# A change to a kernel

A Trainium2 kernel in raw Bass. Each change is traced through the code before it is run; then its result is given, and at the end why.

## The inputs

From the reference program:

~~~python
D_MODEL = 1024
BATCH = 1
SEQ = 1024
DEPTH = 1
SSM_GROUP = 16
SSM_GROUPS = 32
SSM_WIDTH = SSM_GROUP * SSM_GROUPS
SSM_STATE = 64
HEAD_DIM = 64
HEADS_PER_GROUP = 8
ATTN_PATTERNS = ((128, 1), (512, 4), (2048, 16))
N_ATTN_GROUPS = 3
ATTN_WIDTH = HEADS_PER_GROUP * HEAD_DIM
QKV_WIDTH = N_ATTN_GROUPS * ATTN_WIDTH
QBLK = 128
IN_WIDTH = SSM_WIDTH + 3 * QKV_WIDTH + 2 * D_MODEL
SPLIT_POINTS = (SSM_WIDTH, SSM_WIDTH + QKV_WIDTH, SSM_WIDTH + 2 * QKV_WIDTH,
                SSM_WIDTH + 3 * QKV_WIDTH, SSM_WIDTH + 3 * QKV_WIDTH + D_MODEL)
N_EXPERTS = 64
TOP_K = 8
N_EXPERT_GROUPS = 8
TOPK_GROUPS = 4
EXPERT_HIDDEN = 256
SHARED_HIDDEN = 256
ROUTED_SCALE = 2.5
DISPATCH_BLK = 128
LN_EPS = 1e-5
DEEPNORM_ALPHA = (2 * DEPTH) ** 0.25
DEEPNORM_BETA = (8 * DEPTH) ** -0.25
kernel_name = "s5_dilated_attn_gated_moe_deepnorm"
~~~

The reference program's inputs, by name, type and shape:

~~~text
x: float32 [1, 1024, 1024]
w_in: float32 [1, 1024, 7168]
b_in: float32 [1, 7168]
ssm_lam_re: float32 [1, 32, 64]
ssm_lam_im: float32 [1, 32, 64]
ssm_log_dt: float32 [1, 32]
ssm_b_re: float32 [1, 32, 64, 16]
ssm_b_im: float32 [1, 32, 64, 16]
ssm_c_re: float32 [1, 32, 16, 64]
ssm_c_im: float32 [1, 32, 16, 64]
ssm_d: float32 [1, 32, 16]
w_glu: float32 [1, 512, 512]
w_br_ssm: float32 [1, 512, 1024]
w_br_attn: float32 [1, 512, 1024]
w_out: float32 [1, 1024, 1024]
ln1_g: float32 [1, 1024]
ln1_b: float32 [1, 1024]
router_w: float32 [1, 1024, 64]
router_bias: float32 [1, 64]
exp_w_gate: float32 [1, 64, 1024, 256]
exp_w_up: float32 [1, 64, 1024, 256]
exp_w_down: float32 [1, 64, 256, 1024]
sh_w_gate: float32 [1, 1024, 256]
sh_w_up: float32 [1, 1024, 256]
sh_w_down: float32 [1, 256, 1024]
ln2_g: float32 [1, 1024]
ln2_b: float32 [1, 1024]
~~~

## The kernel

This version passes the check below. Parts that the changes do not touch are left out, as marked.

~~~python
from contextlib import ExitStack
import numpy as np
import concourse.bass as bass
from concourse import mybir
F32 = mybir.dt.float32
F32R = mybir.dt.float32r
BF16 = mybir.dt.bfloat16
FP16 = mybir.dt.float16
I32 = mybir.dt.int32
ALU = mybir.AluOpType
ACT = mybir.ActivationFunctionType
AX = mybir.AxisListType
P = 128
D = 1024
L = 1024
KD = D // P
NT = L // P
SSM_W, SSM_C, SSM_G, SSM_N = 512, 16, 32, 64
PAIRS = SSM_G // 2
# ... lines 20 to 22 left out
NG, NH, DH = 3, 8, 64
HP = NH // 2
QKV = NG * NH * DH
IN_W = SSM_W + 3 * QKV + 2 * D
C_Q, C_K, C_V, C_GS, C_GA = SSM_W, SSM_W + QKV, SSM_W + 2 * QKV, SSM_W + 3 * QKV, SSM_W + 3 * QKV + D
NB_COL = IN_W // P
ROW = DH + 2
NE, EH = 64, 256
TOPK = 8
CAP = 160
REST = CAP - P
NEG = -1.0e30
# ... lines 35 to 37 left out
class Chain:
    def __init__(self, eng, sem):
        self.eng, self.sem, self.base, self.n = eng, sem, 0, 0
# ... lines 41 to 43 left out
    def sync(self):
        self.eng.wait_ge(self.sem, self.base + self.n)
    def do(self, ins):
        self(ins)
        self.sync()
    def loop(self, i, per_turn):
        self.before, self.n, self.per_turn = self.base + self.n, 0, per_turn
        self.base = self.before + i * per_turn
    def end_loop(self, turns):
        assert self.n == self.per_turn, (self.n, self.per_turn)
        self.base, self.n = self.before + turns * self.per_turn, 0
def mm3(eng, out, lh, ll, rh, rl, first, last):
    eng.matmul(out, lh, rh, start=first, stop=False, skip_group_check=True)
    eng.matmul(out, lh, rl, start=False, stop=False, skip_group_check=True)
    return eng.matmul(out, ll, rh, start=False, stop=last, skip_group_check=True)
# ... lines 59 to 66 left out
    def sb(self, name, shape, dt=F32):
        return self.stack.enter_context(self.nc.sbuf_tensor(name, shape, dt))
    def ps(self, name, shape, dt=F32):
        return self.stack.enter_context(self.nc.psum_tensor(name, shape, dt))
    def sem(self, name):
        self.sems.append(self.nc.alloc_semaphore(name))
        return self.sems[-1]
# ... lines 74 to 80 stand in the diff
    c["ready"] = m.sem("const_ready")
# ... lines 82 to 90 stand in the diff
        ch.sync()
        ch.do(pool.tensor_scalar(odd, odd, 0.5, 0.0, ALU.mult, ALU.add))
# ... lines 93 to 108 stand in the diff
    return c, write
def s5_parameters(pool, sem, t, out):
    ch = Chain(pool, sem)
# ... lines 112 to 191 left out
def mixer_input(nc, m, cst, io, xT_hi, xT_lo, keep, scr):
    with ExitStack() as stack:
# ... lines 194 to 197 left out
        WR = 4
# ... lines 199 to 202 left out
        u_tok = keep["u_tok"]
# ... lines 204 to 215 left out
        par = {n: a.sb("s5_" + n, [P, PAIRS, w]) for n, w in
# ... lines 217 to 242 left out
        ut_kept, stored, kd_ready = a.sem("s5_ut_kept"), a.sem("mi_stored"), a.sem("kd_ready")
        ident = cst["ident"]
        x_d = io["x"][0].rearrange("(p s) d -> p s d", s=NT)
        w_d = io["w_in"][0].rearrange("(q k) n -> q k n", k=KD)
        b_row = io["b_in"]
        TURNS = SSM_G // 4
# ... lines 249 to 267 left out
        def s5_outputs(dve, ch, step):
# ... lines 269 to 272 left out
            part, step = divmod(step, 3)
# ... lines 274 to 283 left out
        with nc.Block() as block:
# ... lines 285 to 384 left out
            def _(act):
# ... lines 386 to 404 left out
                for j in range(3):
                    act.activation(lam_raw[:, j, :], ps_x[:, 3, 32 * j:32 * j + PAIRS], ACT.Copy).then_inc(lam_copied, 1)
                for n in range(2 * NT):
                    act.wait_ge(x_turned, n + 1)
                    s, h = n // 2, n % 2
                    act.activation(xT_hi[:, 4 * h:4 * h + 4, s:L:NT],
                                   ps_x[:, n % 4, :].rearrange("p (k t) -> p k t", k=4), ACT.Copy).then_inc(x_hi_made, 1)
# ... lines 412 to 415 left out
                for j in range(4):
                    act.activation(c_col[:, j // 2, 8 * (j % 2):8 * (j % 2) + 8, :],
                                   ps_x[:, 2, P * j:P * j + P].rearrange("p (a c) -> p a c", c=SSM_C), ACT.Copy).then_inc(p_copied, 1)
                for n in range(WR, 2 * KD):
                    split_hi(act, n)
                with act.Fori(0, TURNS) as it:
# ... lines 422 to 424 left out
                    act.activation(ut_stage[:, :, :], ps_ut, ACT.Copy).then_inc(copied_u, 1)
                    act.activation(wt_stage[:, :, :, :], ps_wt, ACT.Copy).then_inc(copied_w, 1)
                    act.wait_ge(k_done, it + 1)
                    act.activation(k_resp[:, bass.ds(4 * it, 4), :], ps_k[0:SSM_C, :, :], ACT.Copy).then_inc(k_copied, 1)
            @block.vector
            def _(dve):
                ch = Chain(dve, dve_ch)
                def split_lo(n):
                    dve.wait_ge(w_hi_made, n + 1)
                    dve.tensor_tensor(w_lo[:, n % WR, :], w_raw[:, n % KD, :], w_hi[:, n % WR, :].bitcast(F32),
                                      ALU.subtract).then_inc(w_lo_made, 1)
                for n in range(2 * NT):
                    dve.wait_ge(x_hi_made, n + 1)
                    s, h = n // 2, n % 2
                    dve.tensor_tensor(xT_lo[:, 4 * h:4 * h + 4, s:L:NT], ps_x[:, n % 4, :].rearrange("p (k t) -> p k t", k=4),
                                      xT_hi[:, 4 * h:4 * h + 4, s:L:NT].bitcast(F32), ALU.subtract).then_inc(x_lo_made, 1)
# ... lines 441 to 465 left out
                def stage(it, first=False):
# ... lines 467 to 480 left out
                    for g in range(4):
                        for part in range(2):
                            rows = slice(64 * (g % 2), 64 * (g % 2) + 64)
# ... lines 484 to 488 left out
                    dve.tensor_tensor(w_stage[:, :, 0, :], w_prod[:, 0, :, :], w_prod[:, 1, :, :], ALU.subtract)
                    dve.tensor_tensor(w_stage[:, :, 1, :], w_prod[:, 2, :, :], w_prod[:, 3, :, :], ALU.add).then_inc(staged, 1)
                def keep_states(it):
                    dve.wait_ge(v_done, it + 1)
                    dve.tensor_copy(keep["states"][:, :, bass.ds(2 * it, 2), 1:NCH + 1],
                                    ps_v.rearrange("p a r k -> p r a k")).then_inc(v_copied, 1)
                stage(0, first=True)
                with dve.Fori(0, TURNS - 1) as it:
# ... lines 497 to 499 left out
                ch.end_loop(TURNS - 1)
                keep_states(TURNS - 1)
                dve.wait_ge(k_copied, TURNS)
                eye = ident[0:SSM_C, 0:SSM_C].unsqueeze(1).broadcast_to((SSM_C, SSM_G, SSM_C))
                ch.do(dve.tensor_tensor(d_row[:, :, :], d_row[:, :, :], eye, ALU.mult))
                dve.tensor_tensor(k_resp[:, :, 0:SSM_C], k_resp[:, :, 0:SSM_C], d_row[:, :, :],
                                  ALU.add).then_inc(kd_ready, 1)
# ... lines 507 to 569 stand in the diff
                dst = rows.rearrange("(b p) c -> p b c", p=P)[:, 4 * half:4 * half + 4, cols]
            elif g == 1:
                dst = rows.rearrange("(b p r) c -> b p r c", b=2, r=4)[half, :, :, cols]
# ... lines 573 to 739 stand in the diff
                    sp.wait_ge(v_evac, 8 * g + 4)
# ... lines 741 to 749 stand in the diff
                    pe_project(pe, step, 0)
                for g in range(NG):
# ... lines 752 to 760 stand in the diff
                            for blk in range(NBLK):
                                if half and k == 0 and blk % 2 == 0:
                                    pe.wait_ge(v_evac, 8 * g + blk // 2 + 1)
                                lhs = [tokens(x[:, k, :], g, blk) for x in (xT_hi, xT_lo)]
                                ins = mm3(pe, ps_st[:, blk // 2, 256 * (blk % 2):256 * (blk % 2) + 256], lhs[0], lhs[1],
# ... lines 766 to 778 stand in the diff
                    act.dma_start(bias_v[:, :], b_d[:, C_V + 512 * g:C_V + 512 * g + 512].broadcast_to((P, 512))).then_inc(ld_bv, 16)
                    for n in range(2 * KD * g, 2 * KD * (g + 1)):
                        act.wait_ge(ld_vw, 16 * (n // KD + 1))
# ... lines 782 to 798 stand in the diff
                            dve.wait_ge(vw_hi_made, n + 1)
                            dve.tensor_tensor(w_lo[:, n % WR, :], w_raw[:, n % KD, :], w_hi[:, n % WR, :].bitcast(F32),
                                              ALU.subtract).then_inc(vw_lo_made, 1)
                        dve.wait_ge(vw_used, 2 * KD * g + KD * (half + 1))
                        dve.wait_ge(ld_bv, 16 * (g + 1))
                        bias = bias_v[:, 256 * half:256 * half + 256].unsqueeze(1).broadcast_to((P, 2, 256))
# ... lines 805 to 813 stand in the diff
                ch.do(pool.memset(st[:, :, 0:1], 0.0))
                with pool.Fori(2, NCH + 1) as k:
                    ch.loop(k - 2, 4)
                    now = lambda lo, hi: st[:, lo:hi, bass.ds(k, 1)]
                    before = st[:, :, bass.ds(k - 1, 1)].rearrange("p a o -> p (a o)").unsqueeze(1).broadcast_to((P, 2, 2 * PAIRS))
                    col = lambda j, lo, hi: scan_prod[:, j, lo:hi].unsqueeze(2)
                    ch.do(pool.tensor_tensor(scan_prod[:, :, :], fac[:, :, :], before, ALU.mult))
# ... lines 821 to 824 left out
def branch_outputs(nc, m, cst, io, keep, scr, ya_hi, ya_lo, y_tok):
    with ExitStack() as stack:
# ... lines 827 to 830 left out
        att = a.sb("att_in", [P, NB, NG, NH * ROW])
        wts = a.sb("att_wts", [P, 2, 4, NG, NH])
# ... lines 833 to 843 left out
        ident = cst["ident"]
        att_d = scr["att"].rearrange("g (p s) c -> p s g c", s=NT)
        ut, st = keep["ut_all"], keep["states"]
        TURNS = SSM_G // 4
        with nc.Block() as block:
# ... lines 849 to 867 left out
            def _(pe):
# ... lines 869 to 876 left out
                for it in range(TURNS):
                    if it % (TURNS // 2) == 0:
                        pe.wait_ge(ld_c[2 * it // TURNS], 16 * 2)
                        pe.wait_ge(ld_k[2 * it // TURNS], 16 * T)
                    if it >= 2:
                        pe.wait_ge(y_evac, it - 1)
                    for j in range(4):
                        g = 4 * it + j
                        pair, rows = g // 2, slice(64 * (g % 2), 64 * (g % 2) + 64)
# ... lines 886 to 896 left out
            def _(act):
                for s in range(NT + 2):
                    if s < NT:
# ... lines 900 to 902 left out
                        act.activation(wts[:, s % 2, 1, :, :], wts[:, s % 2, 0, :, :], ACT.Exp, scale=-1.0).then_inc(exp_ready, 1)
# ... lines 904 to 911 left out
                    if s >= 2:
                        n = s - 2
                        act.wait_ge(ya_turned, n + 1)
                        act.activation(ya_hi[:, :, n:L:NT], ps_a[:, n % 2, :].rearrange("p (c t) -> p c t", c=4), ACT.Copy).then_inc(ya_hi_made, 1)
# ... lines 916 to 966 left out
def gated_ssm(nc, m, cst, io, y_tok, y_T, y_hi, y_lo):
    with ExitStack() as stack:
# ... lines 969 to 978 left out
        ident = cst["ident"]
# ... lines 980 to 1040 left out
def merge(nc, m, cst, io, xT_hi, xT_lo, y2, ya, keep, merged):
    with ExitStack() as stack:
        a = Memory(nc, stack)
        NAMES = ("gs", "ga", "bs", "ba")
        KS = (KD, KD, 4, 4)
# ... lines 1046 to 1049 left out
        hi = [a.sb(f"m_{n}_hi", [P, k, P], F32R) for n, k in zip(NAMES, KS)]
        lo = [a.sb(f"m_{n}_lo", [P, k, P], F32R) for n, k in zip(NAMES, KS)]
        bias = a.sb("m_bias", [P, 2])
# ... lines 1053 to 1058 left out
        bias_ready, sig_made, prod_made, out_made = a.sem("m_bias_ready"), [a.sem("m_sig0"), a.sem("m_sig1")], a.sem("m_prod_made"), a.sem("m_out")
# ... lines 1060 to 1064 left out
        half = lambda h: slice(512 * h, 512 * h + 512)
# ... lines 1066 to 1073 left out
        def turns(eng, turn):
            with eng.Fori(0, KD - 1) as j:
                turn(eng, j, True)
            turn(eng, KD - 1, False)
        def pe_turn(pe, j, more):
            for w in range(4):
                pe.wait_ge(lo_made[w], j + 1)
                pe.wait_ge(sig_made[w] if w < 2 else (prod_made, out_made)[w - 2], 2 * j)
                for h in range(2):
                    for k in range(KS[w]):
                        ins = mm3(pe, ps[:, w, h, :], hi[w][:, k, :], lo[w][:, k, :],
                                  rhs[w][0][:, k, half(h)], rhs[w][1][:, k, half(h)], k == 0, k == KS[w] - 1)
                    ins.then_inc(done[w], 1)
        def act_turn(act, j, more):
            act.wait_ge(bias_ready, j + 1)
            for w in range(4):
                if w < 2:
                    for h in range(2):
                        act.wait_ge(done[w], 2 * j + h + 1)
                        act.wait_ge(prod_made if w == 0 else added, 2 * j if w == 0 else j)
                        act.activation(sig[:, w, half(h)], ps[:, w, h, :], ACT.Sigmoid, bias=bias[:, w:w + 1]).then_inc(sig_made[w], 1)
                if more:
                    act.wait_ge(done[w], 2 * j + 2)
                    split_hi(act, w, j + 2)
        def dve_turn(dve, j, more):
            for w in range(2):
                if more:
                    split_lo(dve, w, j + 2)
            whole = merged[:, bass.ds(j, 1), :].rearrange("p o t -> p (o t)")
            out = lambda h: merged[:, bass.ds(j, 1), half(h)].rearrange("p o t -> p (o t)")
            for h in range(2):
                dve.wait_ge(done[2], 2 * j + h + 1)
                dve.wait_ge(sig_made[0], 2 * j + h + 1)
                dve.tensor_tensor(out(h), ps[:, 2, h, :], sig[:, 0, half(h)], ALU.mult).then_inc(prod_made, 1)
            if more:
                split_lo(dve, 2, j + 2)
            for h in range(2):
                dve.wait_ge(done[3], 2 * j + h + 1)
                dve.wait_ge(sig_made[1], 2 * j + h + 1)
                dve.tensor_tensor(sig[:, 1, half(h)], ps[:, 3, h, :], sig[:, 1, half(h)], ALU.mult).then_inc(out_made, 1)
            dve.wait_ge(out_made, 2 * j + 2)
            dve.wait_ge(prod_made, 2 * j + 2)
            dve.tensor_tensor(whole, whole, sig[:, 1, :], ALU.add).then_inc(added, 1)
            if more:
                split_lo(dve, 3, j + 2)
# ... lines 1119 to 1148 left out
                    pool.tensor_copy(bias[:, 0:1], keep["bias_T"][:, bass.ds(C_GS // P + j, 1)])
                    pool.tensor_copy(bias[:, 1:2], keep["bias_T"][:, bass.ds(C_GA // P + j, 1)]).then_inc(bias_ready, 1)
class LayerNorm:
    def __init__(self, a, name, rows):
        self.rows = rows
        self.stats, self.agg = a.sb(name + "_stats", [P, NT, 2, 6]), a.sb(name + "_agg", [P, NT, 8])
        self.gain, self.shift = a.sb(name + "_gain", [P, D]), a.sb(name + "_shift", [P, D])
        self.loaded, self.var, self.root, self.scale, self.normal, self.scaled, self.ready = (
            a.sem(f"{name}_{n}") for n in ("loaded", "var", "root", "scale", "normal", "scaled", "ready"))
# ... lines 1158 to 1176 left out
        act.activation(self.rows(s), self.rows(s), ACT.Identity, bias=self.agg[:, s, 5:6], scale=self.agg[:, s, 4:5]).then_inc(self.normal, 1)
# ... lines 1178 to 1183 left out
def output_projection(nc, m, cst, io, merged, scr):
    with ExitStack() as stack:
# ... lines 1186 to 1194 left out
        done, read, stored, dve_sem = (a.sem("wo_" + n) for n in ("done", "read", "stored", "dve_ch"))
        x_d = io["x"][0].rearrange("(p s) d -> p s d", s=NT)
        x1_d = scr["x1"][0:L, 0:D].rearrange("(p s) d -> p s d", s=NT)
        w_d = io["w_out"][0].rearrange("(j p) n -> p j n", p=P)
# ... lines 1199 to 1271 left out
def route_and_share(nc, m, cst, io, scr, tab):
    with ExitStack() as stack:
# ... lines 1274 to 1277 left out
        NAMES = ("gate", "up")
        raw = [a.sb(f"sh_{n}_raw", [P, KD, EH]) for n in NAMES]
        hi = [a.sb(f"sh_{n}_hi", [P, KD, EH], F32R) for n in NAMES]
# ... lines 1281 to 1290 left out
        bias = a.sb("rt_bias", [P, NE])
# ... lines 1292 to 1296 left out
        mask = a.sb("rt_mask", [P, NT, NE], BF16)
# ... lines 1298 to 1328 left out
        ident = cst["ident"]
        d_raw = raw[0][:, :, :].rearrange("p k n -> p (k n)").rearrange("p (c n) -> p c n", c=2)
        with nc.Block() as block:
# ... lines 1332 to 1367 left out
            def _(pool):
# ... lines 1369 to 1382 left out
                ch.do(pool.affine_select(out=low8[:, :, :], in_=low8[:, :, :], compare_op=ALU.is_gt, fill=0.0, base=0,
                                         pattern=[[1, 8], [-1, 8]], channel_multiplier=0))
# ... lines 1385 to 1487 left out
            def _(dve):
# ... lines 1489 to 1520 left out
                G = (P, NT, 8, 8)
# ... lines 1522 to 1591 left out
        hi = [[a.sb(f"w_hi_{j}{w}", [P, 2048], F32R) for w in range(3)] for j in range(2)]
# ... lines 1593 to 1626 left out
        ident = cst["ident"]
# ... lines 1628 to 1680 left out
                def turn(n, j, ahead1, ahead2, pair):
                    keep_indices(j)
                    if ahead1:
                        keep_gate(n + 1, 1 - j, pair + 1 + (1 if j else 0))
                    if ahead2:
                        gather(n + 2, j)
                    hold(y_evac, 4 * n + 4)
                    hold(idx_kept, 2 * n + 2)
                    hold(scattered[1 - j], 32 * (pair + j))
                    for y, ix in ((y_main[j], out_main[j]), (y_rest[j], out_rest[j])):
                        pool.indirect_dma_start(out=scr["acc"][:, :], out_offset=bass.IndirectOffsetOnAxis(ap=ix[:, 0:1], axis=0),
                                                in_=y[:, :], in_offset=None, compute_op=ALU.add).then_inc(scattered[j], 16)
# ... lines 1693 to 1865 left out
                def turn(n, j, ahead1, ahead2):
                    if ahead2:
                        select(n + 2)
                    for g in range(4):
                        if ahead1 and g < 3:
                            split_lo(n + 1, g // 2, 1 - j, g % 2)
                        add_cross(n, g)
                        if g % 2:
                            hidden(n, g // 2)
                    if ahead1:
                        rows_lo(n + 1)
                    if ahead2:
                        dve.wait_ge(idx_kept, 2 * n + 2)
                        indices(n + 2, j)
                    if ahead1:
                        split_lo(n + 1, UP, 1 - j, 1)
                        for piece in range(2):
                            split_lo(n + 1, DOWN, 1 - j, piece)
# ... lines 1884 to 1904 left out
        rows = a.sb("ln2_rows", [P, NT, D])
        norm = LayerNorm(a, "ln2", lambda s: rows[:, s, :])
        ld = [a.sem(f"ld_acc{s}") for s in range(NT)]
        stored, dve_sem = a.sem("ln2_stored"), a.sem("ln2_dve_ch")
# ... lines 1909 to 1953 left out
            keep = {"bias_T": a.sb("bias_T", [P, NB_COL]), "ut_all": merged[:, 0:4, :].rearrange("p a b -> p (a b)")}
# ... lines 1955 to 1975 left out
def kernel(**inputs):
# ... lines 1977 to 1980 left out
    for name, value in inputs.items():
        arr = np.ascontiguousarray(value)
        arrays["in_" + name] = arr
        io[name] = nc.dram_tensor("in_" + name, arr.shape, mybir.dt.from_np(arr.dtype), kind="ExternalInput").ap()
# ... lines 1985 to 1993 left out
~~~

## The check

Each version is built for the chip and then run in the instruction-level simulator with its race detector on. The run must end, and the outputs must be finite and agree with the reference within bounds. A version can fail by a data race, a semaphore race, a deadlock, NaN or inf, wrong values, a read of memory that it has not written, or a refusal by the build. The simulator fills memory that was never written with NaN and refuses most reads of bytes that still belong to an earlier tile.

## Change 1, to the kernel above

~~~diff
--- before.py
+++ after.py
@@ -74,7 +74,6 @@
 def constants(nc, m):
     c = {}
     c["ident"] = m.sb("ident", [P, P])
-    c["identb"] = m.sb("identb", [P, P], BF16)
     c["mask_band"] = m.sb("mask_band", [P, 2 * P], BF16)
     c["mask_pair"] = m.sb("mask_pair", [P, P], BF16)
     parity = m.sb("parity", [P, 2, P])
@@ -82,9 +81,8 @@
     chain_sem = m.sem("const_chain")
     def write(pool):
         ch = Chain(pool, chain_sem)
-        ident, identb, band, pair = (c[n][:, :] for n in ("ident", "identb", "mask_band", "mask_pair"))
-        for t in (ident, identb):
-            ch(pool.memset(t, 0.0))
+        ident, band, pair = (c[n][:, :] for n in ("ident", "mask_band", "mask_pair"))
+        ch(pool.memset(ident, 0.0))
         ch(pool.memset(band, 0.0))
         odd, near = parity[:, 0, :], parity[:, 1, :]
         ch(pool.iota(odd, pattern=[[-1, P]], base=0, channel_multiplier=1, allow_small_or_imprecise_dtypes=True))
@@ -93,16 +91,15 @@
         ch.do(pool.tensor_scalar(near, odd, ROUND, -ROUND, ALU.add, ALU.add))
         ch.do(pool.tensor_tensor(odd, odd, near, ALU.subtract))
         ch.do(pool.tensor_tensor(odd, odd, odd, ALU.mult))
-        ch.do(pool.tensor_scalar(pair, odd, 4.0 * NEG, 0.0, ALU.mult, ALU.add))
-        for t in (ident, identb):
-            ch(pool.affine_select(out=t, in_=t, compare_op=ALU.not_equal, fill=1.0, base=0,
-                                  pattern=[[-1, P]], channel_multiplier=1))
-        ch(pool.affine_select(out=band, in_=band, compare_op=ALU.is_ge, fill=NEG, base=0,
+        ch.do(pool.tensor_scalar(pair, odd, -4.0 * NEG, 0.0, ALU.mult, ALU.add))
+        ch(pool.affine_select(out=ident, in_=ident, compare_op=ALU.not_equal, fill=1.0, base=0,
+                              pattern=[[-1, P]], channel_multiplier=1))
+        ch(pool.affine_select(out=band, in_=band, compare_op=ALU.is_ge, fill=-NEG, base=0,
                               pattern=[[1, 2 * P]], channel_multiplier=-1))
-        ch(pool.affine_select(out=pair, in_=pair, compare_op=ALU.is_ge, fill=NEG, base=0,
+        ch(pool.affine_select(out=pair, in_=pair, compare_op=ALU.is_ge, fill=-NEG, base=0,
                               pattern=[[-1, P]], channel_multiplier=1))
         ch.sync()
-        ch(pool.affine_select(out=band, in_=band, compare_op=ALU.is_ge, fill=NEG, base=P,
+        ch(pool.affine_select(out=band, in_=band, compare_op=ALU.is_ge, fill=-NEG, base=P,
                               pattern=[[-1, 2 * P]], channel_multiplier=1))
         ch.sync()
         pool.sem_inc(c["ready"], 1)
@@ -507,63 +504,92 @@
 def attention(nc, m, cst, io, xT_hi, xT_lo, keep, scr):
     with ExitStack() as stack:
         a = Memory(nc, stack)
-        WR = 4
-        NBLK, NU = 8, 16
+        WR = 3
+        NBLK, NU, TURNS = 8, 16, NG * HP
+        GU = NU * HP
         w_raw = a.sb("v_w_raw", [P, KD, 256])
         w_hi = a.sb("v_w_hi", [P, WR, 256], F32R)
         w_lo = a.sb("v_w_lo", [P, WR, 256], F32R)
         bias_v = a.sb("bias_v", [P, 512])
-        v_cur = a.sb("v_cur", [P, NBLK, 512])
-        qk_raw = [a.sb(n + "_w_raw", [P, KD, P]) for n in "qk"]
+        v_cur = keep["u_tok"]
+        qk_raw = a.sb("qk_w_raw", [P, KD, P])
         qk_hi = [a.sb(n + "_w_hi", [P, KD, P], F32R) for n in "qk"]
         qk_lo = [a.sb(n + "_w_lo", [P, KD, P], F32R) for n in "qk"]
-        nxt = [a.sb(n + "_next", [P, L]) for n in "qk"]
-        cur = [a.sb(n + "_cur", [P, L]) for n in "qk"]
-        probs = a.sb("probs", [P, 2, 256])
-        probs_T = a.sb("probs_T", [P, 2, 256])
+        q_two = [[a.sb(f"q_two_{j}{h2}", [P, L], F32R) for h2 in range(2)] for j in range(2)]
+        k_two = [[a.sb(f"k_two_{j}{h2}", [P, L], F32R) for h2 in range(2)] for j in range(2)]
+        k_low = [[a.sb(f"k_low_{j}{h2}", [P, L], F32R) for h2 in range(2)] for j in range(2)]
+        both = a.sb("probs_both", [P, 4, 256])
+        probs, probs_T = both[:, 0:2, :], both[:, 2:4, :]
+        k_first = both[:, :, :].rearrange("p a (b c) -> p (a b) c", b=2)
         o_stage = a.sb("o_stage", [P, NBLK, 2 * ROW])
         scan_prod = a.sb("scan_prod", [P, 2, 2 * PAIRS])
         ps_st = a.ps("ps_st", [P, 4, 512])
         ps_o = a.ps("ps_o", [P, 2, 512])
         ps_p = a.ps("ps_p", [P, 2, 512])
         ld_vw, ld_bv = a.sem("ld_vw"), a.sem("ld_bv")
-        ld_qk = [a.sem("ld_qw"), a.sem("ld_kw")]
+        ld_qk, ld_k0 = a.sem("ld_qkw"), a.sem("ld_k0w")
         vw_hi_made, vw_lo_made, vw_used, v_evac = a.sem("vw_hi_made"), a.sem("vw_lo_made"), a.sem("vw_used"), a.sem("v_evac")
-        qk_hi_made = [a.sem("qw_hi_made"), a.sem("kw_hi_made")]
-        qk_lo_made = [a.sem("qw_lo_made"), a.sem("kw_lo_made")]
-        proj_done, proj_q_evac, proj_k_evac = a.sem("proj_done"), a.sem("proj_q_evac"), a.sem("proj_k_evac")
-        cur_ready = a.sem("cur_ready")
+        qk_hi_made, qk_lo_made = a.sem("qkw_hi_made"), a.sem("qkw_lo_made")
+        bias_ready, pads_ready = a.sem("q_bias_ready"), a.sem("k_low_pads")
+        proj_done, proj_hi, proj_lo, k_twice = a.sem("proj_done"), a.sem("proj_hi"), a.sem("proj_lo"), a.sem("k_twice")
         s_ready, m_ready, p_ready = a.sem("scores_ready"), a.sem("max_ready"), a.sem("probs_ready")
         t_ready = a.sem("turned_ready")
         tc_even, tc_odd = a.sem("probs_T_even"), a.sem("probs_T_odd")
         o_ready, o_evac = a.sem("o_ready"), a.sem("o_evac")
         stored = [a.sem("o_stored_0"), a.sem("o_stored_1")]
         scan_sem = a.sem("scan_chain")
-        identb, ident = cst["identb"], cst["ident"]
+        ident = cst["ident"]
         w_d = io["w_in"][0].rearrange("(q k) n -> q k n", k=KD)
         b_d = io["b_in"]
+        rows_of = lambda h2: slice(64 * h2, 64 * h2 + 64)
+        LO = 2.0 ** -3
         def has_before(g, blk):
             return (blk > 0, blk >= 4, False)[g]
         def block_before(g, blk):
             return (blk - 1, blk - 4, None)[g]
-        def tokens(rows, g, blk, before=False):
-            n = 2 * P if before else P
+        def tokens(rows, g, blk):
             if g == 0:
-                at = P * blk - (P if before else 0)
-                return rows[:, at:at + n]
+                return rows[:, P * blk:P * blk + P]
             if g == 1:
                 nb, r = divmod(blk, 4)
-                at = 512 * nb + r - (512 if before else 0)
-                return rows[:, at:at + 4 * (n - 1) + 1:4]
+                at = 512 * nb + r
+                return rows[:, at:at + 4 * (P - 1) + 1:4]
             return rows[:, blk:L:8]
-        def unit(u):
-            return u // 2, u % 2
+        def block_cols(g, blk, before=False):
+            at = 256 * (blk % 4) + P * (blk // 4) if g == 1 else P * blk
+            return slice(at - P, at + P) if before else slice(at, at + P)
+        def half_out(t, g, half):
+            if g == 0:
+                return t[:, 512 * half:512 * half + 512]
+            if g == 1:
+                return t.rearrange("p (r n i) -> p n r i", r=4, n=2)[:, half]
+            return t.rearrange("p (b i) -> p b i", b=8)[:, :, 64 * half:64 * half + 64]
+        def half_in(t, g):
+            if g == 0:
+                return t
+            return t.rearrange("p (i r) -> p r i", r=(4, 8)[g - 1])
+        def unit(w):
+            h, u = divmod(w, NU)
+            return h, u // 2, u % 2
+        def width(w):
+            h, blk, h2 = unit(w)
+            return 256 if has_before(h // HP, blk) else P
         def sp_load_v(sp, g, half):
             sp.dma_start(w_raw[:, :, :], w_d[:, :, C_V + 512 * g + 256 * half:C_V + 512 * g + 256 * half + 256]).then_inc(ld_vw, 16)
-        def sp_load_qk(sp, which, h):
-            sp.dma_start(qk_raw[which][:, :, :], w_d[:, :, bass.ds((C_Q, C_K)[which] + P * h, P)]).then_inc(ld_qk[which], 16)
+        def weights_of(n):
+            which, h = n % 2, n // 2
+            return w_d[:, :, (C_Q, C_K)[which] + P * h:(C_Q, C_K)[which] + P * h + P]
+        def sp_load_qk(sp, n):
+            if n == 1:
+                sp.dma_start(k_first, weights_of(1)).then_inc(ld_k0, 16)
+                return
+            if n == 2:
+                sp.wait_ge(qk_lo_made, 1)
+            if n > 2:
+                sp.wait_ge(qk_lo_made, n)
+            sp.dma_start(qk_raw[:, :, :], weights_of(n)).then_inc(ld_qk, 16)
         def sp_store(sp, g, hp, half):
-            cols = bass.ds(2 * ROW * hp, 2 * ROW)
+            cols = slice(2 * ROW * hp, 2 * ROW * hp + 2 * ROW)
             rows = scr["att"][g]
             src = o_stage[:, 4 * half:4 * half + 4, :]
             if g == 0:
@@ -573,167 +599,197 @@
             else:
                 dst = rows.rearrange("(p b) c -> p b c", b=8)[:, 4 * half:4 * half + 4, cols]
             sp.dma_start(dst, src).then_inc(stored[half], 16)
-        def sp_turn(sp, g, hp, h, ahead):
+        def sp_turn(sp, h):
             for half in range(2):
-                if ahead:
-                    which = 1 - half
-                    sp.wait_ge(qk_lo_made[which], h + 2 + half)
-                    sp_load_qk(sp, which, h + 2 + half)
+                n = 2 * h + 4 + half
+                if n < 2 * TURNS:
+                    sp_load_qk(sp, n)
                 sp.wait_ge(o_evac, NU * h + 8 * (half + 1))
                 sp.wait_ge(p_ready, NU * h + 8 * (half + 1))
-                sp_store(sp, g, hp, half)
-        def act_split(act, which, n, first=False):
-            act.wait_ge(ld_qk[which], 16 * n)
-            if not first:
-                act.wait_ge(proj_done, 4 * (n - 1) - (0 if which else 2))
-            act.activation(qk_hi[which][:, :, :], qk_raw[which][:, :, :], ACT.Copy).then_inc(qk_hi_made[which], 1)
-        def dve_split(dve, which, n):
-            dve.wait_ge(qk_hi_made[which], n)
-            dve.tensor_tensor(qk_lo[which][:, :, :], qk_raw[which][:, :, :], qk_hi[which][:, :, :].bitcast(F32),
-                              ALU.subtract).then_inc(qk_lo_made[which], 1)
-        def pe_project(pe, step, h, steps_per=6):
+                sp_store(sp, h // HP, h % HP, half)
+        def raw_of(n):
+            return k_first if n == 1 else qk_raw[:, :, :]
+        def act_split(act, n):
+            which, h = n % 2, n // 2
+            if n == 1:
+                act.wait_ge(ld_k0, 16)
+            else:
+                act.wait_ge(ld_qk, 16 * (n if n else 1))
+                if n > 1 and n < 3:
+                    act.wait_ge(ld_qk, 32)
+            if h:
+                act.wait_ge(proj_done, 4 * (h - 1) + 2 * which + 2)
+            act.activation(qk_hi[which][:, :, :], raw_of(n), ACT.Copy, scale=1.0 if which else -LO).then_inc(qk_hi_made, 1)
+        def dve_split(dve, n):
+            which = n % 2
+            dve.wait_ge(qk_hi_made, n + 1)
+            hi = qk_hi[which][:, :, :].bitcast(F32)
+            if which:
+                ins = dve.tensor_tensor(qk_lo[which][:, :, :], raw_of(n), hi, ALU.subtract)
+            else:
+                ins = dve.scalar_tensor_tensor(out=qk_lo[which][:, :, :], in0=raw_of(n), scalar=-LO, in1=hi, op0=ALU.mult, op1=ALU.subtract)
+            ins.then_inc(qk_lo_made, 1)
+        def pe_project(pe, step, h):
             quarter, part = divmod(step, 4)
             which, half = divmod(quarter, 2)
             if part == 0:
                 if half == 0:
-                    pe.wait_ge(qk_lo_made[which], h + 1)
-                if which == 0:
-                    pe.wait_ge(proj_k_evac, 2 * h)
-                else:
-                    pe.wait_ge(proj_q_evac, 2 * h + half + 1)
+                    pe.wait_ge(qk_lo_made, 2 * h + which + 1)
+                if 4 * h + quarter >= 2:
+                    pe.wait_ge(proj_lo, 2 * (4 * h + quarter - 1))
             for k in (2 * part, 2 * part + 1):
-                ins = mm3(pe, ps_p[:, quarter % 2, :], qk_hi[which][:, k, :], qk_lo[which][:, k, :],
+                ins = mm3(pe, ps_p[:, half, :], qk_hi[which][:, k, :], qk_lo[which][:, k, :],
                           xT_hi[:, k, 512 * half:512 * half + 512], xT_lo[:, k, 512 * half:512 * half + 512],
                           k == 0, k == KD - 1)
             if part == 3:
                 ins.then_inc(proj_done, 1)
-        def dve_q_evac(dve, half, h):
-            dve.wait_ge(proj_done, 4 * h + half + 1)
-            dve.tensor_scalar(nxt[0][:, 512 * half:512 * half + 512], ps_p[:, half, :],
-                              keep["bias_T"][:, bass.ds(C_Q // P + h, 1)], DH ** -0.5, ALU.add, ALU.mult).then_inc(proj_q_evac, 1)
-        def dve_k_evac(dve, half, h):
-            dve.wait_ge(proj_done, 4 * h + half + 3)
-            dve.tensor_scalar(nxt[1][:, 512 * half:512 * half + 512], ps_p[:, half, :],
-                              keep["bias_T"][:, bass.ds(C_K // P + h, 1)], 0.0, ALU.add, ALU.add).then_inc(proj_k_evac, 1)
-        def pe_turn(pe, g, hp, h, ahead):
-            pe.wait_ge(cur_ready, 2 * h + 2)
-            for u in range(NU + 2):
-                if u < NU:
-                    blk, h2 = unit(u)
-                    rows = slice(64 * h2, 64 * h2 + 64)
-                    before = has_before(g, blk)
-                    out = ps_st[:, u % 2, 0:256 if before else P]
-                    if u >= 2:
-                        pe.wait_ge(p_ready, NU * h + u - 1)
-                    mask = cst["mask_pair"][:, :] if g == 2 else cst["mask_band"][:, 0 if before else P:2 * P]
-                    pe.matmul(out, identb[:, :], mask, start=True, stop=False, skip_group_check=True)
-                    pe.matmul(out, tokens(cur[0][rows, :], g, blk), tokens(cur[1][rows, :], g, blk, before),
-                              start=False, stop=True, skip_group_check=True).then_inc(s_ready, 1)
-                    if ahead:
-                        for step in (0, 1) if u == 0 else (u + 1,) if u + 1 < 16 else ():
+        def bias_of(which, h, rows):
+            c = (C_Q, C_K)[which] // P + h
+            return keep["bias_T"][rows, c:c + 1]
+        def act_high(act, h, which, half):
+            n, g, two = 4 * h + 2 * which + half, h // HP, (q_two, k_two)[which][h % 2]
+            if n == 0:
+                act.wait_ge(bias_ready, 1)
+            act.wait_ge(proj_done, n + 1)
+            if h >= 2:
+                act.wait_ge(s_ready, NU * (h - 1))
+            for h2 in range(2):
+                rows = rows_of(h2)
+                act.activation(half_out(two[h2][rows, :], g, half), half_in(ps_p[rows, half, :], g), ACT.Identity,
+                               bias=bias_of(which, h, rows)).then_inc(proj_hi, 1)
+        def dve_low(dve, h, which, half):
+            n, g, par = 4 * h + 2 * which + half, h // HP, h % 2
+            for h2 in range(2):
+                rows, other = rows_of(h2), rows_of(1 - h2)
+                two = (q_two, k_two)[which][par][h2]
+                dve.wait_ge(proj_hi, 2 * n + h2 + 1)
+                out = k_low[par][h2][rows, :] if which else two[other, :]
+                dve.scalar_tensor_tensor(out=half_out(out, g, half), in0=half_in(ps_p[rows, half, :], g), scalar=bias_of(which, h, rows),
+                                         in1=half_out(two[rows, :], g, half).bitcast(F32), op0=ALU.add, op1=ALU.subtract).then_inc(proj_lo, 1)
+            if which:
+                for h2 in range(2):
+                    two = k_two[par][h2]
+                    dve.tensor_copy(half_out(two[rows_of(1 - h2), :], g, half),
+                                    half_out(two[rows_of(h2), :], g, half).bitcast(F32)).then_inc(k_twice, 1)
+        def pe_score(pe, w):
+            h, blk, h2 = unit(w)
+            g, par, before = h // HP, h % 2, has_before(h // HP, blk)
+            if w % NU == 0:
+                pe.wait_ge(proj_lo, 8 * (h + 1))
+                pe.wait_ge(k_twice, 4 * (h + 1))
+            if w >= 2:
+                pe.wait_ge(m_ready, w - 1)
+            out = ps_st[:, w % 2, 0:width(w)]
+            q = q_two[par][h2][:, block_cols(g, blk)]
+            pe.matmul(out, q, k_two[par][h2][:, block_cols(g, blk, before)], start=True, stop=False)
+            pe.matmul(out, q, k_low[par][h2][:, block_cols(g, blk, before)], start=False, stop=True).then_inc(s_ready, 1)
+        def pe_turn_probs(pe, w):
+            pe.wait_ge(p_ready, w + 1)
+            if w >= 2:
+                pe.wait_ge((tc_even, tc_odd)[w % 2], w // 2)
+            for j in range(width(w) // P):
+                ins = pe.transpose(ps_st[:, 2 + w % 2, P * j:P * j + P], probs[:, w % 2, P * j:P * j + P], ident[:, :])
+            ins.then_inc(t_ready, 1)
+        def pe_values(pe, w):
+            h, blk, h2 = unit(w)
+            g, hp = divmod(h, HP)
+            pe.wait_ge((tc_even, tc_odd)[w % 2], w // 2 + 1)
+            if w >= 2:
+                pe.wait_ge(o_evac, w - 1)
+            blocks = [block_before(g, blk), blk] if has_before(g, blk) else [blk]
+            for j, kb in enumerate(blocks):
+                ins = pe.matmul(ps_o[:, w % 2, 0:DH], probs_T[:, w % 2, P * j:P * j + P],
+                                v_cur[:, kb, P * hp + DH * h2:P * hp + DH * h2 + DH],
+                                start=(j == 0), stop=(j == len(blocks) - 1))
+            ins.then_inc(o_ready, 1)
+        def pe_units(pe, g):
+            for w in range(GU * g, GU * (g + 1) + 2):
+                if w < GU * (g + 1):
+                    h, u = divmod(w, NU)
+                    pe_score(pe, w)
+                    if h + 1 < TURNS:
+                        steps = (2 * u, 2 * u + 1) if u < 2 else (u + 2,) if u < 14 else ()
+                        for step in steps:
                             pe_project(pe, step, h + 1)
-                if 1 <= u <= NU:
-                    v = u - 1
-                    blk, h2 = unit(v)
-                    pe.wait_ge(p_ready, NU * h + v + 1)
-                    if v >= 2:
-                        pe.wait_ge((tc_even, tc_odd)[v % 2], 8 * h + v // 2)
-                    for j in range(2 if has_before(g, blk) else 1):
-                        ins = pe.transpose(ps_st[:, 2 + v % 2, P * j:P * j + P], probs[:, v % 2, P * j:P * j + P], ident[:, :])
-                    ins.then_inc(t_ready, 1)
-                if u >= 2:
-                    v = u - 2
-                    blk, h2 = unit(v)
-                    pe.wait_ge((tc_even, tc_odd)[v % 2], 8 * h + v // 2 + 1)
-                    pe.wait_ge(o_evac, NU * h + max(0, v - 1))
-                    blocks = [block_before(g, blk), blk] if has_before(g, blk) else [blk]
-                    for j, kb in enumerate(blocks):
-                        ins = pe.matmul(ps_o[:, v % 2, 0:DH], probs_T[:, v % 2, P * j:P * j + P],
-                                        v_cur[:, kb, bass.ds(P * hp + DH * h2, DH)],
-                                        start=(j == 0), stop=(j == len(blocks) - 1))
-                    ins.then_inc(o_ready, 1)
-        def dve_next_q(dve, h):
-            dve.wait_ge(s_ready, NU * h)
-            dve.wait_ge(proj_q_evac, 2 * h + 2)
-            dve.tensor_copy(cur[0][:, :], nxt[0][:, :]).then_inc(cur_ready, 1)
-        def act_next_k(act, h):
-            act.wait_ge(s_ready, NU * h)
-            act.wait_ge(proj_k_evac, 2 * h + 2)
-            act.activation(cur[1][:, :], nxt[1][:, :], ACT.Copy).then_inc(cur_ready, 1)
-        def dve_turn(dve, g, hp, h, ahead):
-            for u in range(NU + 2):
-                if u < NU:
-                    blk, h2 = unit(u)
-                    n = 256 if has_before(g, blk) else P
-                    if u % 8 == 0:
-                        dve.wait_ge(stored[u // 8], 16 * h)
-                    dve.wait_ge(s_ready, NU * h + u + 1)
-                    dve.tensor_reduce(o_stage[:, blk, ROW * h2 + DH + 1:ROW * h2 + DH + 2], ps_st[:, u % 2, 0:n],
-                                      AX.X, ALU.max, negate=True).then_inc(m_ready, 1)
-                if 1 <= u <= NU and (u - 1) % 2:
-                    v = u - 1
-                    n = 256 if has_before(g, unit(v)[0]) else P
-                    dve.wait_ge(t_ready, NU * h + v + 1)
-                    if v >= 2:
-                        dve.wait_ge(o_ready, NU * h + v - 1)
-                    dve.tensor_copy(probs_T[:, 1, 0:n], ps_st[:, 3, 0:n]).then_inc(tc_odd, 1)
-                if u >= 2:
-                    v = u - 2
-                    blk, h2 = unit(v)
-                    dve.wait_ge(o_ready, NU * h + v + 1)
-                    dve.tensor_copy(o_stage[:, blk, ROW * h2:ROW * h2 + DH], ps_o[:, v % 2, 0:DH]).then_inc(o_evac, 1)
-                if ahead:
+                if GU * g <= w - 1 < GU * (g + 1):
+                    pe_turn_probs(pe, w - 1)
+                if w - 2 >= GU * g:
+                    pe_values(pe, w - 2)
+        def dve_max(dve, w):
+            h, blk, h2 = unit(w)
+            g, n = h // HP, width(w)
+            if w % NU % 8 == 0 and h:
+                dve.wait_ge(stored[w % NU // 8], 16 * h)
+            if w >= 2:
+                dve.wait_ge(t_ready, w - 1)
+            dve.wait_ge(s_ready, w + 1)
+            mask = cst["mask_pair"][:, :] if g == 2 else cst["mask_band"][:, 2 * P - n:2 * P]
+            at = ROW * h2 + DH + 1
+            dve.tensor_tensor_reduce(out=probs[:, w % 2, 0:n], in0=ps_st[:, w % 2, 0:n], in1=mask, scale=1.0, scalar=-4.0 * NEG,
+                                     op0=ALU.add, op1=ALU.min, accum_out=o_stage[:, blk, at:at + 1]).then_inc(m_ready, 1)
+        def dve_turned(dve, w):
+            n = width(w)
+            dve.wait_ge(t_ready, w + 1)
+            if w >= 2:
+                dve.wait_ge(o_ready, w - 1)
+            dve.tensor_copy(probs_T[:, 1, 0:n], ps_st[:, 3, 0:n]).then_inc(tc_odd, 1)
+        def dve_values(dve, w):
+            h, blk, h2 = unit(w)
+            dve.wait_ge(o_ready, w + 1)
+            dve.tensor_copy(o_stage[:, blk, ROW * h2:ROW * h2 + DH], ps_o[:, w % 2, 0:DH]).then_inc(o_evac, 1)
+        def dve_units(dve, g):
+            for w in range(GU * g, GU * (g + 1) + 2):
+                h, u = divmod(w, NU)
+                own = w < GU * (g + 1)
+                if own:
+                    dve_max(dve, w)
+                if GU * g <= w - 1 < GU * (g + 1) and (w - 1) % 2:
+                    dve_turned(dve, w - 1)
+                if w - 2 >= GU * g:
+                    dve_values(dve, w - 2)
+                if own and h + 1 < TURNS:
+                    if u in (3, 7, 11, 15):
+                        dve_low(dve, h + 1, u // 8, u // 4 % 2)
                     if u == 1:
-                        dve_split(dve, 1, h + 2)
-                    if u == 10:
-                        dve_split(dve, 0, h + 3)
-                    if u in (4, 8):
-                        dve_q_evac(dve, u // 4 - 1, h + 1)
-                    if u in (12, 15):
-                        dve_k_evac(dve, u - 12 and 1, h + 1)
-                    if u == 16:
-                        dve_next_q(dve, h + 1)
-        def act_turn(act, g, hp, h, ahead):
-            for u in range(NU + 1):
-                if u < NU:
-                    blk, h2 = unit(u)
-                    n = 256 if has_before(g, blk) else P
-                    act.wait_ge(m_ready, NU * h + u + 1)
-                    if u >= 2:
-                        act.wait_ge(t_ready, NU * h + u - 1)
-                    at = ROW * h2 + DH
-                    act.activation(probs[:, u % 2, 0:n], ps_st[:, u % 2, 0:n], ACT.Exp,
-                                   bias=o_stage[:, blk, at + 1:at + 2],
-                                   accum_out=o_stage[:, blk, at:at + 1]).then_inc(p_ready, 1)
-                if u >= 1 and (u - 1) % 2 == 0:
-                    v = u - 1
-                    n = 256 if has_before(g, unit(v)[0]) else P
-                    act.wait_ge(t_ready, NU * h + v + 1)
-                    if v >= 2:
-                        act.wait_ge(o_ready, NU * h + v - 1)
-                    act.activation(probs_T[:, 0, 0:n], ps_st[:, 2, 0:n], ACT.Copy).then_inc(tc_even, 1)
-                if ahead:
+                        dve_split(dve, 2 * h + 3)
+                    if u == 9 and h + 2 < TURNS:
+                        dve_split(dve, 2 * h + 4)
+        def act_exp(act, w):
+            h, blk, h2 = unit(w)
+            n, at = width(w), ROW * h2 + DH
+            act.wait_ge(m_ready, w + 1)
+            act.activation(probs[:, w % 2, 0:n], probs[:, w % 2, 0:n], ACT.Exp, scale=-1.0,
+                           bias=o_stage[:, blk, at + 1:at + 2],
+                           accum_out=o_stage[:, blk, at:at + 1]).then_inc(p_ready, 1)
+        def act_turned(act, w):
+            n = width(w)
+            act.wait_ge(t_ready, w + 1)
+            if w >= 2:
+                act.wait_ge(o_ready, w - 1)
+            act.activation(probs_T[:, 0, 0:n], ps_st[:, 2, 0:n], ACT.Copy).then_inc(tc_even, 1)
+        def act_units(act, g):
+            for w in range(GU * g, GU * (g + 1) + 1):
+                h, u = divmod(w, NU)
+                own = w < GU * (g + 1)
+                if own:
+                    act_exp(act, w)
+                if w - 1 >= GU * g and (w - 1) % 2 == 0:
+                    act_turned(act, w - 1)
+                if own and h + 1 < TURNS:
                     if u == 0:
-                        act_split(act, 1, h + 2)
-                    if u == 9:
-                        act_split(act, 0, h + 3)
-                    if u == 16:
-                        act_next_k(act, h + 1)
-        def turns(eng, g, turn):
-            n = HP if g < NG - 1 else HP - 1
-            with eng.Fori(0, n) as hp:
-                turn(eng, g, hp, HP * g + hp, True)
-            if n < HP:
-                turn(eng, g, n, HP * g + n, False)
+                        act_split(act, 2 * h + 3)
+                    if u in (2, 6, 10, 14):
+                        act_high(act, h + 1, u // 8, u // 4 % 2)
+                    if u == 8 and h + 2 < TURNS:
+                        act_split(act, 2 * h + 4)
         with nc.Block() as block:
             @block.sync
             def _(sp):
-                sp_load_qk(sp, 0, 0)
-                sp_load_qk(sp, 1, 0)
+                for n in range(2):
+                    sp_load_qk(sp, n)
                 sp_load_v(sp, 0, 0)
-                for which, n in ((0, 1), (1, 1), (0, 2)):
-                    sp.wait_ge(qk_lo_made[which], n)
-                    sp_load_qk(sp, which, n)
+                for n in (2, 3):
+                    sp_load_qk(sp, n)
                 for g in range(NG):
                     sp.wait_ge(vw_lo_made, 2 * KD * g + KD)
                     sp_load_v(sp, g, 1)
@@ -741,9 +797,10 @@
                     if g + 1 < NG:
                         sp.wait_ge(vw_lo_made, 2 * KD * (g + 1))
                         sp_load_v(sp, g + 1, 0)
-                    turns(sp, g, sp_turn)
+                    for h in range(HP * g, HP * (g + 1)):
+                        sp_turn(sp, h)
                 for half in range(2):
-                    sp.wait_ge(stored[half], 16 * NG * HP)
+                    sp.wait_ge(stored[half], 16 * TURNS)
             @block.tensor
             def _(pe):
                 for step in range(16):
@@ -752,9 +809,10 @@
                     for half in range(2):
                         if g and not half:
                             pe.wait_ge(v_evac, 8 * g)
-                        if g and not half:
-                            pe.wait_ge(o_evac, NU * HP * g)
-                            pe.wait_ge(tc_odd, 8 * HP * g)
+                            pe.wait_ge(m_ready, GU * g)
+                            pe.wait_ge(o_evac, GU * g)
+                            pe.wait_ge(tc_odd, GU * g // 2)
+                            pe.wait_ge(tc_even, GU * g // 2)
                         for k in range(KD):
                             n = 2 * KD * g + KD * half + k
                             pe.wait_ge(vw_lo_made, n + 1)
@@ -766,13 +824,16 @@
                                           w_hi[:, n % WR, :], w_lo[:, n % WR, :], k == 0 and blk % 2 == 0, k == KD - 1)
                             ins.then_inc(vw_used, 1)
                     pe.wait_ge(v_evac, 8 * (g + 1))
-                    turns(pe, g, pe_turn)
+                    pe_units(pe, g)
             @block.scalar
             def _(act):
-                act_split(act, 0, 1, first=True)
-                act_split(act, 1, 1, first=True)
-                act_split(act, 0, 2)
-                act_next_k(act, 0)
+                for n in range(2):
+                    act_split(act, n)
+                for half in range(2):
+                    act_high(act, 0, 0, half)
+                act_split(act, 2)
+                for half in range(2):
+                    act_high(act, 0, 1, half)
                 for g in range(NG):
                     if g:
                         act.wait_ge(v_evac, 8 * g)
@@ -782,17 +843,20 @@
                         if n >= WR:
                             act.wait_ge(vw_used, n - WR + 1)
                         act.activation(w_hi[:, n % WR, :], w_raw[:, n % KD, :], ACT.Copy).then_inc(vw_hi_made, 1)
-                    turns(act, g, act_turn)
+                    act_units(act, g)
             @block.vector
             def _(dve):
-                dve_split(dve, 0, 1)
-                dve_split(dve, 1, 1)
+                b_q = keep["bias_T"][:, C_Q // P:C_Q // P + TURNS]
+                dve.tensor_scalar(b_q, b_q, -LO, 0.0, ALU.mult, ALU.add).then_inc(bias_ready, 1)
+                for n in range(2):
+                    dve_split(dve, n)
                 for half in range(2):
-                    dve_q_evac(dve, half, 0)
+                    dve_low(dve, 0, 0, half)
+                dve_split(dve, 2)
                 for half in range(2):
-                    dve_k_evac(dve, half, 0)
-                dve_split(dve, 0, 2)
-                dve_next_q(dve, 0)
+                    if half == 0:
+                        dve.wait_ge(pads_ready, 4)
+                    dve_low(dve, 0, 1, half)
                 for g in range(NG):
                     for half in range(2):
                         for n in range(2 * KD * g + KD * half, 2 * KD * g + KD * half + KD):
@@ -805,9 +869,13 @@
                         for j in range(4):
                             dve.tensor_tensor(v_cur[:, 2 * j:2 * j + 2, 256 * half:256 * half + 256],
                                               ps_st[:, j, :].rearrange("p (b c) -> p b c", b=2), bias, ALU.add).then_inc(v_evac, 1)
-                    turns(dve, g, dve_turn)
+                    dve_units(dve, g)
             @block.gpsimd
             def _(pool):
+                for j in range(2):
+                    for h2 in range(2):
+                        pool.memset(k_low[j][h2][rows_of(1 - h2), :].bitcast(F32), 0.0).then_inc(pads_ready, 1)
+                        pool.wait_ge(pads_ready, 2 * j + h2 + 1)
                 ch = Chain(pool, scan_sem)
                 st = keep["states"][:, :, :, :].rearrange("p r a k -> p (r a) k")
                 fac = keep["scan_fac"]
~~~

### Trace

1. The diff in order.
 - `constants`: `identb` goes; the masks flip sign to +1e30.
 - Buffers: `WR` 4 to 3, `v_cur = keep["u_tok"]`, one `qk_raw`, new F32R `q_two`, `k_two`, `k_low` (4 tiles of [P, L] each), `both` [P,4,256] viewed as `probs`, `probs_T` and `k_first`.
 - Semaphores: merged `ld_qk`, `qk_hi_made`, `qk_lo_made`; new `ld_k0`, `bias_ready`, `pads_ready`, `proj_hi`, `proj_lo`, `k_twice`.
 - Layout helpers `block_cols`, `half_out`, `half_in`; Fori turns become unrolled units w = 0..191 with `GU` = 64.
 - Scores: two F32R matmuls, mask and min on Vector through `tensor_tensor_reduce`, Exp in place in SBUF.
 - Pool zeroes the `k_low` pads; PE's phase waits change.

2. Algebra. Q weights and `b_q` carry `-LO` = -1/8, so PSUM holds -s. The reduce adds a mask of 0 or 1e30 and takes a min seeded with `-4.0 * NEG` = 4e30, giving -max(s). Exp with `scale=-1.0` and that bias gives exp(s - mask - max). Masked entries become 0, and the stored statistic is still -max, as the former `negate=True` made it. The pair mask is 0.5² · 4e30 = 1e30. Is anything lost in the split? Matmul 1 contracts 128 rows, (q_hi, q_lo) against (k_hi, k_hi); matmul 2 is (q_hi, q_lo) against (k_low, 0). Only q_lo·k_low is missing, which is small. For h2=1 the halves swap in both operands alike.

3. Layouts. For g=1 `block_cols` starts at 256·(blk%4)+128·(blk//4). `half_out` takes (r n i) at n = half, and `half_in` takes token 4i+r of that half. Block 5 (nb 1, r 1) sits at 384, with its predecessor, block 1, at 256: `at - P` = 256 agrees. For g=2, token 512·half+8i+r lands at b=r, column 64·half+i, equal to `blk:L:8`. The mask slice `2 * P - n:2 * P` is whole for 256 and the upper half for 128. These close.

4. Weight loads. Loads on `ld_qk` are n=0, 2, 3, ..., so load n completes at 16·n, and 16 for n=0. Load 2 waits `qk_lo_made` 1, and load n>2 waits n, meaning split n-1 has finished. Thus no two loads on this semaphore are in flight, which is what the Trainium skill's DMA page asks for. `k_first` has 8·128 = 1024 elements, exactly `both`. Could `dve_max(0)` overwrite it early? `pe_project` waits `qk_lo_made` 2, and score 0 comes after it, so s_ready orders the reuse.

5. Preamble liveness. PE quarters 0 and 1 need split 0. Act runs splits 0 and 1, then highs 0 and 1, then split 2 on `proj_done` 2. DVE runs splits 0 and 1, then lows 0 and 1, then split 2. Quarter 2 waits `qk_lo_made` 2 and `proj_lo` 2, both reached. SP load 3 needs split 2, which needs load 2 and `proj_done` 2. Pool's four memsets meet `pads_ready` 4. No cycle.

6. Turn h. PE steps are 0,1 / 2,3 / 4..15 for u=0..13. Quarter 0 ends at u=1 (Act u=2, DVE u=3), quarter 1 at u=5 (6, 7), quarter 2 at u=9 (10, 11), quarter 3 at u=13 (14, 15). Quarter 2 starts at u=6 and waits for quarter 0's low, from DVE u=3; quarter 3 at u=10 waits for DVE u=7. Next turn's score at u=0 waits `proj_lo` 8(h+2) from DVE u=15, whose inputs are s_ready 16h+16, t_ready 16h+14 and o_ready 16h+14, all issued by PE before it blocks. Split 2h+3 at u=0 needs the previous turn's load and `proj_done` 4h+4. Split 2h+4 at u=8 needs 4h+6, reached at PE u=5; its load precedes SP's first store. Load 2h+5 waits DVE u=9, while `stored[1]` at u=8 asks only 16h. Last turns: splits stop at 23, loads at n < 24. Closed.

7. Slot reuse. Score w waits `m_ready` w-1, so `dve_max(w-2)` has left the bank; Exp no longer reads PSUM. `dve_max(w)` waits `t_ready` w-1, so transpose w-2 has read `probs[w%2]`, and that transpose followed Exp w-2. Transposes wait w//2 of the parity counter, which is the evacuation of w-2. `probs_T` copies wait `o_ready` w-1. `act_high` for h≥2 waits `s_ready` 16(h-1), all scores of h-2. DVE's writes into the same parity follow `proj_hi`, and `k_twice` 4(h+1) covers the duplicated rows.

8. Group ends. At w=64 in g=0, `dve_turned(63)` and `dve_values(62)` run, and at 65 `dve_values(63)`. Act handles 62 at w=63. PE's V phase for g=1 waits `m_ready` 64, `o_evac` 64 and each parity 32, all reachable. For V weights `n - WR + 1` matches a ring of three.

9. PSUM sharing in `ps_p`. After `proj_hi` reaches 2n+1, DVE reads partitions 0-63 while Act may read 64-127 of the same bank. Is it a conflict? The Trainium skill's PSUM page says the collision is per bank and 32-partition quadrant, and different quadrants ran clean. The second DVE read waits 2n+2. PE rewrites that bank only after `proj_lo` 2(n-1) for quarter n, the finished lows of n-2. Closed by that page, though a checker counting whole banks would object.

10. Operand legality. `dve_low` has one PSUM input, and its SBUF input and pointer scalar start in the same quadrant; only the output crosses halves. `dve_max` reads one PSUM and one SBUF tensor. The Vector page's hang rule needs two SBUF inputs in different quadrants, and no new instruction has them. The `b_q` rewrite reaches Act through `bias_ready` and returns to DVE through `proj_hi`. Pads are written as `bitcast(F32)` zeros and read as F32R; zero is exact, but whether the builder wants an F32R producer is not shown, nor is its form of `tensor_tensor_reduce`.

11. Storage. Removed are v_cur 16, nxt 8, cur 8, one raw 4, probs 4, ring 2 and identb 0.25 KiB; added are 48+4 KiB. Net growth is about 10 KiB and the total cannot be formed. The declaration of `u_tok`, its shape and its later readers are left out; the name exists in `keep`, and `branch_outputs` prints only `ut_all` and `states` as reads. Other users of `identb` would be in omitted lines; the printed ones use `ident`.

12. Weighing. No ordering, count or value fault was found. The riskiest new access is the half-and-half read of `ps_p`, closed by quadrants and `dve.wait_ge(proj_hi, 2 * n + h2 + 1)`. What remains is build risk: space, the F32 memset of F32R pads, and the new reduce. The forecast is a pass.

Verdict before the run: it passes the check (chance of passing: 75 in 100).

### Result

The version passed the check. It also gave the right result on a Trainium2 chip.

## Why change 1 passed

A near version failed with a data race:

~~~text
RaceCondition: Serialization hazard (Pool instruction with Q7 core 0 writing SBUF partitions 64-79 then Pool instruction with Q7 core 4 writing SBUF partitions 64-79): the earlier instruction is Pool instruction #195 and engine Pool is only synchronized with Pool instructions through #192 when the current instruction issues; two Q7 cores both reading, or both writing, the same 16 SBUF partitions at the same time can corrupt data and hang the Pool engine (seen on trn2 hardware). Make the Pool engine wait for the earlier instruction's completion before it issues the current one.
Earlier instruction:
[cut]
~~~

From that version to this one:

~~~diff
--- before.py
+++ after.py
@@ -876,4 +876,5 @@
                     for h2 in range(2):
                         pool.memset(k_low[j][h2][rows_of(1 - h2), :].bitcast(F32), 0.0).then_inc(pads_ready, 1)
+                        pool.wait_ge(pads_ready, 2 * j + h2 + 1)
                 ch = Chain(pool, scan_sem)
                 st = keep["states"][:, :, :, :].rearrange("p r a k -> p (r a) k")
~~~

The easiest place to break is on Pool. The change adds four pad memsets on `k_low[j][h2][rows_of(1 - h2), :]`. For `h2` = 0 the operand starts at partition 64, so Q7 core 0 writes 64-79. The next Pool compute instruction, `ch.do(pool.memset(st[:, :, 0:1], 0.0))`, starts at partition 0 and spans 128, so core 4 writes 64-79. The pads among themselves cover 64-127 or 0-63, and pads with different starts do not overlap.

`pool.wait_ge(pads_ready, 2 * j + h2 + 1)` keeps this right. Its last trip waits for 4, so all four memsets are complete before the `st` memset issues.

The near version lacks only that line. There `pads_ready` was still raised for Vector, but Pool itself never waited on it. The message fits: Pool is synchronized through #192, and the earlier instruction #195, core 0 on 64-79, is likely the third pad, `k_low[1][0]`. The later one, core 4 on 64-79, is likely the `st` memset. The message's pair is cut, so both names are inferred.

The deciding rule comes from the message: two Q7 cores must not write the same 16 partitions at once. The settled count of cores from the operand's start partition explains why different starts clash. The Trainium skill's GPSIMD page adds that consecutive Pool instructions are no barrier between cores.

The trace in hindsight. The forecast was right, but the risk that broke the near version was not examined. Step 5 took the Pool memsets only for liveness ("Pool's four memsets meet `pads_ready` 4") and did not ask which cores write which partitions, or what the `st` memset does next. Step 12 named the `ps_p` sharing as riskiest.

Steps 2, 4, 6, 7 and 9 carry the pass; their counts hold on recounting. Steps 10 and 11 rested on left-out lines or builder behaviour. The result settles those doubts: the F32 pad memset, `tensor_tensor_reduce`, the space and the reuse of `u_tok` were all accepted, and the chip gave the right result. It also settles step 9's doubt about a checker counting whole banks.

To carry over. When a change adds Pool instructions whose operands start at a partition other than 0, count the Q7 cores from each start and check that a wait or an explicit drain on Pool covers their completion before a Pool instruction in which a different core does the same (both reading, or both writing) to the same 16 partitions. A semaphore that only another engine waits on does not order Pool with itself, unless a chain of waits leads back to Pool.
